# A change to a kernel

A Trainium2 kernel in raw Bass. Each change is traced through the code before it is run; then its result is given, and at the end why.

## The inputs

From the reference program:

~~~python
D_MODEL = 2048
BATCH = 1
SEQ = 128
DEPTH = 2
DEC_BATCH = 1
DEC_SEQ = 128
PAST_LEN = 128
GRID_W = 64
HEAD_DIM = 128
N_Q_HEADS = D_MODEL // HEAD_DIM
N_KV_HEADS = 4
Q_PER_KV = N_Q_HEADS // N_KV_HEADS
ATTN_WIDTH = N_Q_HEADS * HEAD_DIM
KV_WIDTH = N_KV_HEADS * HEAD_DIM
WINDOW = 128
BLOCK = 128
ROPE_BASE = 10000.0
SSD_WIDTH = 2 * D_MODEL
SSD_HEADDIM = 64
N_SSD_HEADS = SSD_WIDTH // SSD_HEADDIM
D_STATE = 128
N_SSD_GROUPS = 8
HEADS_PER_GROUP = N_SSD_HEADS // N_SSD_GROUPS
SSD_CHUNK = 128
D_CONV = 5
BC_WIDTH = N_SSD_GROUPS * D_STATE
CONV_WIDTH = SSD_WIDTH + 2 * BC_WIDTH
EPS = 1e-6
IN_SPLITS = (ATTN_WIDTH, KV_WIDTH, KV_WIDTH, ATTN_WIDTH, CONV_WIDTH, SSD_WIDTH, N_SSD_HEADS, N_SSD_HEADS, D_MODEL, D_MODEL)
IN_WIDTH = 19584
kernel_name = 'bidir_ssd_swa_hybrid_dit_step'
~~~

The reference program's inputs, by name, type and shape:

~~~text
x_prompt: float32 [1, 128, 2048]
x_sample: float32 [1, 128, 2048]
c: float32 [1, 2048]
cache_k: float32 [1, 2, 128, 4, 128]
cache_v: float32 [1, 2, 128, 4, 128]
state_ssm_fwd: float32 [1, 2, 64, 64, 128]
state_ssm_bwd: float32 [1, 2, 64, 64, 128]
c_ctx: float32 [2048]
norm_g: float32 [2, 2048]
w_mod: float32 [2, 2048, 6144]
b_mod: float32 [2, 6144]
w_in: float32 [2, 2048, 19584]
conv_w: float32 [2, 5, 6144]
conv_b: float32 [2, 6144]
attn_sink: float32 [2, 16]
a_log_fwd: float32 [2, 64]
a_log_bwd: float32 [2, 64]
dt_bias_fwd: float32 [2, 64]
dt_bias_bwd: float32 [2, 64]
d_skip: float32 [2, 64]
ssd_norm_g: float32 [2, 4096]
w_pa: float32 [2, 2048, 2048]
w_ps: float32 [2, 4096, 2048]
w_out: float32 [2, 2048, 2048]
final_norm_g: float32 [2048]
~~~

## The kernel

This version passes the check below. Parts that the changes do not touch are left out, as marked.

~~~python
from contextlib import ExitStack
import concourse.bass as bass
from concourse import mybir
F32 = mybir.dt.float32
F32R = mybir.dt.float32r
ACT = mybir.ActivationFunctionType
ALU = mybir.AluOpType
AX_X = mybir.AxisListType.X
P = 128
D_MODEL = 2048
DEPTH = 2
TOK = 128
# ... lines 13 to 17 left out
HP = 64
NH = SSD_WIDTH // HP
NG = 8
HG = NH // NG
D_STATE = 128
BC_WIDTH = NG * D_STATE
# ... lines 24 to 27 left out
KT = D_MODEL // P
# ... lines 29 to 36 left out
PH_BC = PH_DT + 1
PH_SSD = PH_BC + 4
PH_PS = PH_SSD + 2 * NG
# ... lines 40 to 43 left out
CHUNKS = PH_OUT + 4
U_BC = 0
U_SSD = U_BC + 2
U_PS = U_SSD + NG
# ... lines 48 to 51 left out
USES = U_OUT + 2
PHASES = 9
NQ = 17
K_ID, K_U, K_L, K_COS, K_SIN, K_MOD, K_SEL, K_WIDTH = 0, 128, 256, 384, 512, 640, 648, 712
# ... lines 56 to 59 left out
MOD_CHUNKS = tuple((layer, col) for layer in range(DEPTH) for col in range(6))
# ... lines 61 to 64 left out
    L, lc = divmod(c, CHUNKS)
# ... lines 66 to 70 left out
def raw_tiles():
    after, m = {}, GROUP_TILES
    for layer in range(DEPTH):
        base = 8 * layer * CHUNKS
# ... lines 75 to 103 left out
def raw_order():
    of_half, of_tile, n = [], {}, 0
    for half in range(8 * DEPTH * CHUNKS):
# ... lines 107 to 113 left out
HOLDS = dict([(n, ("half", i)) for i, n in enumerate(LOAD_OF_HALF)] + [(n, ("tile", i)) for i, n in LOAD_OF_TILE.items()])
def constants():
    import numpy as np
    k = np.zeros((P, K_WIDTH), np.float32)
    t = np.arange(P)
    k[:, K_ID:K_ID + P] = np.eye(P)
# ... lines 120 to 122 left out
    freqs = (np.float32(10000.0) ** (-np.arange(half, dtype=np.float32) / np.float32(half))).astype(np.float32)
    for sec, pos in enumerate((t // 64, t % 64)):
        ang = pos.astype(np.float32)[:, None] * freqs[None, :]
        for hf, sign in enumerate((-1.0, 1.0)):
            at = sec * 64 + hf * 32
            k[:, K_COS + at:K_COS + at + 32] = np.cos(ang)
            k[:, K_SIN + at:K_SIN + at + 32] = sign * np.sin(ang)
# ... lines 130 to 143 left out
    def wait(self, n=None):
        self.eng.wait_ge(self.sem, self.n if n is None else n)
    def reset(self):
        if self.n:
            self.eng.wait_ge(self.sem, self.n)
            self.eng.sem_clear(self.sem)
            self.n = 0
def layout(inputs):
    import numpy as np
    def halves(w):
        depth, rows, cols = w.shape
        return w.reshape(depth, rows // 256, 2, P, cols // N, N).transpose(0, 4, 1, 3, 2, 5).reshape(depth, cols // N, rows // 256, P, 2 * N)
    given = {k: np.asarray(v) for k, v in inputs.items()}
    w_in, w_mod = given["w_in"], given["w_mod"]
    given["w_in"] = halves(np.concatenate([w_in[:, :, :C_DT], w_in[:, :, C_GA:]], axis=2))
    given["w_dt"] = w_in[:, :, C_DT:C_GA].reshape(DEPTH, 1, D_MODEL // 256, 2, P, 2 * NH).transpose(0, 1, 2, 4, 3, 5)\
        .reshape(DEPTH, 1, D_MODEL // 256, P, 4 * NH)
    for name in ("w_ps", "w_pa", "w_out"):
        given[name] = halves(given[name])
# ... lines 163 to 168 stand in the diff
    with ExitStack() as ctx:
        def sb(name, shape, dt=F32):
            return ctx.enter_context(nc.sbuf_tensor(name, shape, dt))
        def sem(name):
            return ctx.enter_context(nc.semaphore(name))
        x_dram = nc.dram_tensor("x_scratch", (2, TOK, D_MODEL), F32).ap()
        gate_dram = nc.dram_tensor("gate_scratch", (2, D_MODEL), F32).ap()
        hT_h = sb("hT_h", [P, KT, 256], F32R)
        hT_l = sb("hT_l", [P, KT, 256], F32R)
        with nc.sbuf_tensor("Zt", [P, Z_SLOTS, MOD_N], F32) as place:
            Zt = place
        Z = sb("Z", [P, 2, 32, 256], F32R)
        yT_h, yT_l = Z[:, 0], Z[:, 1]
        aT_h, aT_l = Z[:, 0, 0:16], Z[:, 0, 16:32]
        mT_h, mT_l = Z[:, 1, 0:16], Z[:, 1, 16:32]
        raw = sb("raw", [P, SLOTS, 2 * N])
        w_h = sb("w_h", [P, 4, 2, N], F32R)
        w_l = sb("w_l", [P, 4, 2, N], F32R)
        X = sb("X", [P, 4096])
        x2 = X[:].rearrange("p (s n) -> p s n", s=2)
        xc = X[:, 0:1024]
        xt = X[:, 1024:2048].rearrange("p (s n) -> p s n", s=2)
        y = X[:, 2048:3072].rearrange("p (s n) -> p s n", s=2)
        zs = X[:, 3072:4096].rearrange("p (s n) -> p s n", s=2)
        arena = sb("arena", [P, 9472])
        used_to = [0]
        def part(n, at=None):
            at = used_to[0] if at is None else at
            used_to[0] = at + n
            assert used_to[0] <= 9472
# ... lines 199 to 211 stand in the diff
            return BCX[:, q:q + 2, :].rearrange("p d (s n) -> p d s n", s=2)
        def Bt(q):
            return BC[:, NG + q, 0:P]
        h32 = [part(1024, 1024 * i) for i in range(4)]
        sq_dump = part(512, 512)
        rows = part(512, 4096).rearrange("p (t n) -> p t n", t=4)
        arow, dtb = [part(2 * NH) for _ in range(2)]
        xT = part(4096, 5376)
        xn = part(4096, 5376).rearrange("p (s n) -> p s n", s=2)
        dtz, dte, dtu, dtd, dtv, dtT = [part(256, 5376 + 256 * i) for i in range(6)]
        kT = part(1536, 0).rearrange("p (g b n) -> p g b n", g=4, b=3)
        vA = part(1536).rearrange("p (b n) -> p b n", b=3)
        qt = part(1024).rearrange("p (s n) -> p s n", s=2)
        qT = part(1024).rearrange("p (s h n) -> p s h n", s=2, h=4)
        Pc = part(512).rearrange("p (h n) -> p h n", h=4)
        Pl = part(1024).rearrange("p (h n) -> p h n", h=4)
        kraw = Pc.rearrange("p h n -> p (h n)")
        PT = part(1536).rearrange("p (b n) -> p b n", b=3)
        rtmp = PT[:, 0]
        zaT = part(1024)
        sg = part(1024, 8448).rearrange("p (s n) -> p s n", s=2)
        m32 = part(1024, 0).rearrange("p (s n) -> p s n", s=2)
        gb = [part(1024, 1024 + 1024 * i).rearrange("p (s n) -> p s n", s=2) for i in range(2)]
        xch = [part(1024, 3072 + 1024 * i).rearrange("p (s n) -> p s n", s=2) for i in range(2)]
        fng = part(2048, 5376)
        sel32 = part(NH, 4864)
        modg = part(512, 0).rearrange("p (t n) -> p t n", t=2)
        gbias = part(512).rearrange("p (t n) -> p t n", t=2)
        cst = sb("cst", [P, K_SEL])
        ident, Umat, Lmat = cst[:, K_ID:K_ID + P], cst[:, K_U:K_U + P], cst[:, K_L:K_L + P]
        one = cst[0:P, K_U + P - 1:K_U + P]
        sel = sb("sel", [P, NH], F32R)
        cond = sb("cond", [P, KT, 32])
        modcol = sb("modcol", [P, DEPTH, 3, KT])
# ... lines 246 to 256 left out
        PM = ctx.enter_context(nc.psum_tensor("PM", [P, 4, 512], F32))
        A = ctx.enter_context(nc.psum_tensor("A", [P, 4, 512], F32))
# ... lines 259 to 267 left out
        act_chain, dve_chain, pool_chain = sem("act_chain"), sem("dve_chain"), sem("pool_chain")
        S = {}
        def s_(name):
            if name not in S:
                S[name] = sem(name)
            return S[name]
        me = [None]
        DMA = 16
# ... lines 276 to 289 left out
        def hi_half(act, c, i, n=N):
# ... lines 291 to 294 left out
            act.activation(w_h[:, k % RING, :, 0:n], half_raw(k, n), ACT.Copy).then_inc(hi_ready, 1)
# ... lines 296 to 300 left out
        def mm_half(pe, c, i, kind, banks, hi, lo, last=7):
# ... lines 302 to 309 left out
            for kk in range(2):
                kt, wh = 2 * i + kk, w_h[:, k % RING, kk, :]
                if kind == "tok":
# ... lines 313 to 322 left out
            for kk in range(2):
                kt, wl = 2 * i + kk, w_l[:, k % RING, kk, :]
                if kind == "tok":
# ... lines 326 to 351 left out
        def mod_evac(act, q):
            act.wait_ge(mod_used, KT * (q + 1))
            act.wait_ge(s_("modsb_read"), q)
            act.activation(modsb[:], A[:, 3, 0:256], ACT.Copy).then_inc(s_("mod_evac"), 1)
        def cols_out(q):
            return A[:, 0, 0:16] if q == 0 else A[:, 3, 256:272] if q < 4 else A[:, 2, 0:16]
        def mod_cols(pe, q):
            pe.wait_ge(s_("mod_evac"), q + 1)
            pe.wait_ge(s_("modsb_read"), q)
            for c in range(2):
                mm = pe.matmul(cols_out(q)[:, c * 8:(c + 1) * 8], modsb[:, c * P:(c + 1) * P], cst[:, K_MOD:K_MOD + 8],
# ... lines 363 to 387 left out
        def wait_alone(eng, semaphore, value):
            eng.wait_ge(semaphore, value)
            eng.sem_inc(wait_passed, 1)
# ... lines 391 to 396 left out
        def span(start, n):
            return slice(start, start + n) if isinstance(start, int) else bass.ds(start, n)
# ... lines 399 to 409 left out
        def _(sp):
            at = [0]
            def load(src):
# ... lines 413 to 415 left out
                sp.dma_start(raw[:, n % SLOTS, 0:src.shape[-1]], src).then_inc(raw_loaded[n % SLOTS], DMA)
# ... lines 417 to 437 left out
            sp.dma_start(cst[:], a["cst"][:, 0:K_SEL]).then_inc(s_("const_loaded"), DMA)
            for m in range(KT):
                tile_to_z(m)
            for L in range(DEPTH):
                base = L * CHUNKS
                for g in range(4):
                    for i in (2 * g, 2 * g + 1):
                        half(L, base + PH_DT, i, a["w_dt"], 0)
# ... lines 446 to 449 left out
                for g in range(NG):
                    chunk(L, base + PH_SSD + g * 2, a["w_in"], B_XBC + g)
                    chunk(L, base + PH_SSD + g * 2 + 1, a["w_in"], B_ZS + g)
# ... lines 453 to 475 left out
        def _(pe):
# ... lines 477 to 480 left out
            def halves(c, kind, par, use, hi, lo, steps, first=0, n_halves=8):
                bank_wait(pe, par, use)
                for i in range(n_halves):
                    mm_half(pe, c, i, kind, pair(par), hi, lo, last=n_halves - 1)
                    tiles_behind(K(c, i))
                    for step in steps.get(first + i, ()):
                        step()
            def transpose(out, in_):
                return pe.transpose(out, in_, ident[0:in_.shape[0], 0:in_.shape[0]])
# ... lines 490 to 498 left out
            def layer(L, more):
                base, ub = L * CHUNKS, L * USES
# ... lines 501 to 509 left out
                def x_T(q):
# ... lines 511 to 519 left out
                    src = xn if L else x2
                    for t in range(4):
                        for s in range(2):
                            mm = transpose(x_banks(q)[:, t // 2, (t % 2) * 256 + s * P:(t % 2) * 256 + (s + 1) * P],
                                           src[:, s, (4 * q + t) * P:(4 * q + t + 1) * P])
# ... lines 525 to 548 left out
                for at in range(8 * FIRST):
# ... lines 550 to 558 left out
                    if at == 2:
                        bank_wait(pe, 1, ub + U_BC)
                    if at == 4:
                        bank_wait(pe, 0, ub + U_BC)
                    mm_half(pe, c, i, "ch" if lc else "dt", bc_banks(lc - 1) if lc else A[:, 0:1, :], hT_h, hT_l)
# ... lines 564 to 585 left out
                    fp32(A[:, 3, 0:256].rearrange("p (d s n) -> p d s n", d=2, s=2)[:, 1], Lmat, SA[:, 10:12, :], False)
                    fp32(A[:, 3, 256:384].rearrange("p (d n) -> p d n", d=2), one.to_broadcast([P, P]),
                         SA[:, 8:12:2, :], False).then_inc(s_("acs_ready"), 1)
                    for ds in range(4):
                        for w in range(2):
                            mm = fp32(A[NH * w:NH * w + NH, 0, ds * P:(ds + 1) * P], SA[:, 8 + ds, :], (Umat, Lmat)[ds // 2], ds == 0)
                    mm.then_inc(s_("acsT_done"), 1)
                halves(base + PH_BC + 3, "ch", 1, ub + U_BC + 1, hT_h, hT_l, {3: [log_decays]})
                end_phase(pe)
                def cb(q):
                    if q == 0:
                        pe.wait_ge(s_("conv_silu"), L * 12 + 3)
                        pe.wait_ge(s_("H_ready"), L + 1)
                        pe.wait_ge(s_("tail_ready"), L + 1)
                    if q == 4:
                        pe.wait_ge(s_("conv_silu"), L * 12 + 4)
                    if q >= 4:
                        pe.wait_ge(s_(("cb_even", "cb_odd")[q % 2]), L * 4 + (q - 4) // 2 + 1)
# ... lines 604 to 624 stand in the diff
                    mm = pe.matmul(b, sel[:, q * HG + h:q * HG + h + 1].to_broadcast([P, P]), H[:].rearrange("p d s n -> p (d s n)"),
# ... lines 626 to 632 stand in the diff
                        mm = fp32(A[:, d, :], BC[:, NG + q, P:256], ST[:, d, :], True)
                    mm.then_inc(s_("yoff_done"), 1)
                def xt_T(q):
                    pe.wait_ge(s_("xc_ready"), L * NG + q + 1)
                    pe.wait_ge(bank_free[1], ub + U_SSD + q + 2)
                    for s in range(2):
                        for t in range(4):
                            mm = transpose(PM[:, 2 + s, t * P:(t + 1) * P], xc[:, t * 256 + s * P:t * 256 + (s + 1) * P])
                    mm.then_inc(s_("xt_T"), 1)
                def y_diag(q, h):
                    if h == 0:
                        pe.wait_ge(s_("yoff_read"), L * NG + q + 1)
                        pe.wait_ge(s_("xt_ready"), L * NG + q + 1)
                    pe.wait_ge(s_("M_ready"), (L * NG + q) * HG + h + 1)
                    for s in range(2):
                        mm = fp32(A[:, s, h * HP:(h + 1) * HP], E[h % 4][:, 0, s, :], xt[:, s, h * HP:(h + 1) * HP], h == 0)
                    mm.then_inc(s_("y_part"), 1)
                def y_T(q):
# ... lines 651 to 660 left out
                def final_states(q):
                    pe.wait_ge(s_("exp_done"), (L * NG + q) * HG + HG)
                    pe.wait_ge(s_("xw_ready"), L * NG + q + 1)
                    for d in range(2):
                        for t in range(4):
                            mm = fp32(A[:, 2 + d, t * P:(t + 1) * P], xw[:, d, t * P:(t + 1) * P], Bt(q), t == 0)
                    mm.then_inc(s_("stf_done"), 1)
                def banks_back(q):
                    pe.wait_ge(s_("xt_ready"), L * NG + q + 1)
                    if q:
                        pe.wait_ge(s_("yT_read"), L * NG + q)
                def ssd_steps(q):
                    st = {0: [], 1: [lambda: y_start(q)], 2: [lambda: xt_T(q)], 11: [lambda: final_states(q)]}
                    if q:
                        st[4] = [lambda: y_T(q - 1)]
                    for h in range(HG):
                        st[h] = [lambda h=h: decay(q, h)] + st.get(h, [])
                        st[4 + h] = st.get(4 + h, []) + [lambda h=h: y_diag(q, h)]
# ... lines 679 to 688 stand in the diff
                end_phase(pe)
                def y_ready(n):
                    pe.wait_ge(s_("yT_read"), L * NG + n + ONE)
                def ps_body(j, steps):
                    halves(base + PH_PS + j * 3, "tok", 0, ub + U_PS + j, hT_h, hT_l, steps)
                    halves(base + PH_PS + j * 3 + 1, "tok", 1, ub + U_PS + j, yT_h, yT_l, steps, first=8, n_halves=16)
                st = ssd_steps(NG - 1)
                st[18] = [lambda: y_T(NG - 1)]
                st[21] = [lambda: y_ready(NG)]
                ps_body(0, st)
                for j in range(1, 4):
                    ps_body(j, {})
                end_phase(pe)
                def k_T():
                    if L == 0:
                        pe.wait_ge(s_("modsb_read"), 7)
                    pe.wait_ge(s_("k_ready"), L + 1)
                    pe.wait_ge(s_("kv_loaded"), (L + 1) * 2 * DMA)
                    for b, src in enumerate((kraw, qt[:, 1], qt[:, 0])):
                        for h in range(N_KV):
                            mm = transpose(A[:, b, h * P:(h + 1) * P], src[:, h * P:(h + 1) * P])
                    mm.then_inc(s_("k_T"), 1)
                halves(base + PH_KV, "tok", 0, ub + U_KV, hT_h, hT_l, {5: [lambda: mod_cols(pe, 6)]} if L == 0 else {})
                halves(base + PH_KV + 1, "tok", 1, ub + U_KV, hT_h, hT_l, {7: [k_T]})
# ... lines 713 to 722 left out
                def scores(g):
# ... lines 724 to 726 left out
                    kTg = kT[:, span(g, 1), :, :].rearrange("p g b n -> p (g b n)")
# ... lines 728 to 747 left out
                def q_body(g, steps):
                    st = dict(steps)
                    st[13] = [lambda: q_scores(g)]
                    halves(base + PH_Q + g * 2, "tok", 0, ub + U_Q + g, hT_h, hT_l, st)
                    halves(base + PH_Q + g * 2 + 1, "ch", 1, ub + U_Q + g, hT_h, hT_l, st, first=8)
# ... lines 753 to 767 left out
                def pa_body(j, steps):
                    c = base + PH_PA + j * 2
                    halves(c, "tok", 0, ub + U_PA + j, hT_h, hT_l, steps)
                    halves(c + 1, "tok", 1, ub + U_PA + j, aT_h, aT_l, steps, first=8)
# ... lines 772 to 784 left out
                for j in range(4):
# ... lines 786 to 792 left out
                    halves(base + PH_OUT + j, "tok", j % 2, ub + U_OUT + j // 2, mT_h, mT_l, st)
                end_phase(pe)
            for layer_index in range(0, DEPTH - 1):
                layer(layer_index, True)
            layer(DEPTH - 1, False)
        @block.scalar
        def _(act):
# ... lines 800 to 802 left out
            def halves(c, steps, first=0, n_halves=8, n=N):
                for i in range(n_halves):
                    hi_half(act, c, i, n)
                    for step in steps.get(first + i, ()):
                        step()
            for s, v in enumerate((a["c_ctx"], a["c"][0])):
# ... lines 809 to 814 left out
            act.activation(modcol[:].rearrange("p l w k -> p (l w k)"), A[:, 1, 0:96], F.Copy).then_inc(s_("modcol_ready"), 1)
# ... lines 816 to 831 left out
            def layer(L, more):
                base = L * CHUNKS
                def params():
                    act.wait_ge(s_("rows_T"), L + 1)
                    act.activation(chw[:], A[:, 3, 0:320], F.Copy).then_inc(s_("chw_ready"), 1)
                    act.wait_ge(s_("small_loaded"), (L + 1) * 5 * DMA)
                    act.activation(arow, arow, F.Exp).then_inc(s_("arow_exp"), 1)
                def h_hi(q):
                    act.wait_ge(s_("h32_ready"), L * 4 + q + 1)
                    act.activation(hT_h[:, 4 * q:4 * q + 4].rearrange("p k n -> p (k n)"), h32[q], F.Copy)\
                        .then_inc(s_("hT_hi"), 1)
                def xT_copy(q):
                    act.wait_ge(s_("xn_T"), q + 1)
                    act.activation(xT[:, q * 1024:(q + 1) * 1024], x_banks(q).rearrange("p b n -> p (b n)"), F.Copy)\
                        .then_inc(s_("xT_copied"), 1)
                def dt_copy():
                    chunk_done(act, base + PH_DT)
                    act.activation(dtT, A[:, 0, 0:256], F.Copy).then_inc(s_("dt_copied"), 1)
# ... lines 850 to 870 left out
                def H_hi():
                    act.wait_ge(s_("acsT_done"), L + 1)
                    act.activation(H[:].rearrange("p d s n -> p (d s n)"), A[:, 0, :], F.Copy).then_inc(s_("H_hi"), 1)
# ... lines 874 to 880 left out
                if L == 0:
# ... lines 882 to 889 left out
                    act.activation(sel[:], sel32, F.Copy).then_inc(s_("const_cast"), 1)
                    h_hi(0)
                    for g in range(3):
                        st[8 * g + 6] = [lambda g=g: mod_evac(act, g + 1)]
                        st[8 * g + 7] = [lambda g=g: h_hi(g + 1)]
                else:
                    st[3] = [lambda: squares_x(3, L * 4), lambda: h_hi(0)]
                    st[4] = [lambda: h_hi(1)]
                    st[5] = [lambda: h_hi(2), lambda: mod_evac(act, 10)]
                    st[6] = [lambda: h_hi(3)]
                for at in range(8 * FIRST):
                    g, (lc, ii) = at // 8, divmod(at % 8, 2)
                    hi_half(act, base + lc, 2 * g + ii, N if lc else 2 * NH)
                    for step in st.get(at, ()):
                        step()
                end_phase(act)
                end_phase(act)
                halves(base + PH_BC + 3, st, first=32)
                def cb_odd(q):
# ... lines 909 to 917 stand in the diff
                        act.wait_ge(s_("yz_ready"), L * NG + q)
                    act.activation(zs[:], PM[:, 2:4, :], F.Silu).then_inc(bank_free[1], 1)
                def xt_evac(q):
                    act.wait_ge(s_("xt_T"), L * NG + q + 1)
                    if q:
                        act.wait_ge(s_("yD_ready"), L * NG + q)
                    act.activation(xt[:], PM[:, 2:4, :], F.Copy).then_inc(s_("xt_ready"), 1)
                def exp(q, h):
                    G = L * NG + q
                    act.wait_ge(s_("decay_done"), G * HG + h + 1)
                    if h >= 4:
                        act.wait_ge(s_("y_part"), G * HG + h - 3)
                    e = E[h % 4]
                    for d in range(2):
                        for s in range(2):
                            ins = act.activation(e[:, d, s, :], A[:, 2 + h % 2, (2 * d + s) * P:(2 * d + s + 1) * P],
                                                 F.Relu, scale=-1.0, bias=SA[:, 2 * d + s, q * HG + h:q * HG + h + 1])
                    ch.link(ins)
                    ch.wait()
                    act.activation(e, e, F.Exp, scale=-1.0).then_inc(s_("exp_done"), 1)
                def y_hi(q):
                    act.wait_ge(s_("yT_done"), L * NG + q + 1)
                    src = A[:, 0:2, :] if q == NG - 1 else PM[:, 2:4, :]
                    for t in range(4):
                        mm = act.activation(yT_h[:, q * 4 + t, :], src[:, t // 2, (t % 2) * 256:(t % 2 + 1) * 256], F.Copy,
                                            scale=chw[:, 288 + q * 4 + t:289 + q * 4 + t])
                    mm.then_inc(s_("y_hi"), 1)
                def stores(q):
                    act.wait_ge(s_("stf_done"), L * NG + q + 1)
                    act.activation(xw[:], A[:, 2:4, :], F.Copy).then_inc(s_("st_stored"), 1)
                def squares(q):
                    act.wait_ge(s_("yz_ready"), L * NG + q + 1)
                    for s in range(2):
                        if s:
                            ch.wait()
                        ch.link(act.activation(E[0].rearrange("p d s n -> p (d s n)"), y[:, s], F.Square, accum_out=ss[:, s:s + 1]))
# ... lines 954 to 960 stand in the diff
                        st[6] = st[6] + [lambda: y_hi(q - 1)]
                    return st
                def conv(g):
                    chunk_done(act, base + PH_SSD + g * 2)
                    act.wait_ge(s_("chw_ready"), L + 1)
                    act.wait_ge(s_("conv_silu"), L * 12 + 4 + g)
                    if g:
                        act.wait_ge(s_("xt_T"), L * NG + g)
                    for t in range(4):
                        mm = act.activation(xc[:, t * 256:(t + 1) * 256].rearrange("p (s n) -> p s n", s=2),
                                            psum_sub(pair(0), t), F.Identity,
                                            bias=taps(5, 4 * g + t), scale=taps(2, 4 * g + t))
                    mm.then_inc(s_("conv_center"), 1)
                def silu(g):
                    act.wait_ge(s_("conv_done"), L * 12 + 4 + g + 1)
                    ins = act.activation(xc, xc, F.Silu)
                    ins.then_inc(s_("xc_ready"), 1)
                    act.wait_ge(s_("xc_ready"), L * NG + g + 1)
                    act.sem_inc(s_("conv_silu"), 1)
                def ssd_body(g, steps):
                    st = {k: list(v) for k, v in steps.items()}
# ... lines 982 to 985 left out
                    halves(base + PH_SSD + g * 2, st)
                    halves(base + PH_SSD + g * 2 + 1, st, first=8)
                    ch.reset()
                ssd_body(0, {0: [decays], 3: [lambda: center(3)], 5: [lambda: bc_silu(3), lambda: end_phase(act)], 8: [lambda: cb_odd(1)], 10: [lambda: cb_odd(3)],
                             12: [lambda: cb_odd(5)], 14: [lambda: cb_odd(7)]})
# ... lines 991 to 993 left out
                def sigmoid(c, use):
                    chunk_done(act, c)
                    act.wait_ge(s_("sg_used"), L * 8 + use)
                    act.wait_ge(s_("y_part"), (L + 1) * NG * HG)
# ... lines 998 to 1000 left out
                def ps_body(j, steps):
                    st = {k: list(v) for k, v in steps.items()}
# ... lines 1003 to 1005 left out
                    halves(base + PH_PS + j * 3 + 1, st, first=8, n_halves=16)
# ... lines 1007 to 1016 left out
                def k_evac():
                    after_phase(act, L, 5)
                    chunk_done(act, base + PH_KV)
                    act.activation(qt[:, 0], PM[:, 0], F.Copy).then_inc(s_("kc_ready"), 1)
                def kT_evac():
                    act.wait_ge(s_("k_T"), L + 1)
                    act.activation(kT[:].rearrange("p g b n -> p b g n"),
                                   A[:, 0:3, :].rearrange("p b (g n) -> p b g n", g=4), F.Copy).then_inc(s_("kT_ready"), 1)
                    chunk_done(act, base + PH_KV + 1)
                    act.wait_ge(s_("kv_loaded"), (L + 1) * 2 * DMA)
                    act.activation(vA[:, 2], PM[:, 2], F.Copy)
                    act.activation(vA[:, 1], PM[:, 3], F.Copy).then_inc(bank_free[1], 1)
# ... lines 1029 to 1033 left out
                def q_evac(g):
                    chunk_done(act, base + PH_Q + g * 2)
                    act.wait_ge(s_("q_T"), L * 4 + g + ONE)
                    act.activation(qt[:, 0], PM[:, 0], F.Copy).then_inc(s_("qc_ready"), 1)
                def qT_evac(g):
                    act.wait_ge(s_("q_T"), L * 4 + g + 1 + ONE)
                    act.wait_ge(s_("scores_done"), L * 4 + g + ONE)
                    act.activation(qT[:].rearrange("p s h n -> p s (h n)"), A[:, 0:2, :], F.Copy).then_inc(s_("qT_ready"), 1)
# ... lines 1042 to 1051 left out
                def attn_steps(q):
                    G = L * 4 + q
                    def pT_evac():
                        act.wait_ge(s_("p_T"), G + 1 + ONE)
                        act.activation(PT[:], A[:, 0:3, :], F.Copy).then_inc(s_("PT_ready"), 1)
# ... lines 1057 to 1059 left out
                    def a_hi():
                        act.wait_ge(s_("a_read"), G + 1 + ONE)
                        act.activation(aT_h[:, span(q * 4, 4), :],
                                       zaT.rearrange("p (k n) -> p k n", k=4), F.Copy).then_inc(s_("a_hi"), 1)
                    return {1: [lambda: qT_evac(q)], 3: [lambda: soft(q)], 7: [pT_evac], 10: [a_hi]}
                def q_body(g, steps):
                    st = {k: list(v) for k, v in steps.items()}
                    st[11] = [lambda: q_evac(g)]
                    halves(base + PH_Q + g * 2, st)
                    halves(base + PH_Q + g * 2 + 1, st, first=8)
# ... lines 1070 to 1073 left out
                def m_hi(q):
                    act.wait_ge(s_("m_T"), L * 4 + q + 1 + ONE)
                    act.activation(mT_h[:, span(q * 4, 4), :],
                                   m_banks(q).rearrange("p b (k n) -> p (b k) n", k=2), F.Copy).then_inc(s_("m_hi"), 1)
                def pa_body(j, steps):
                    c = base + PH_PA + j * 2
                    st = {k: list(v) for k, v in steps.items()}
                    st[11] = [lambda: sigmoid(c, j + 4)] + st.get(11, [])
                    halves(c, st)
                    halves(c + 1, st, first=8)
# ... lines 1084 to 1105 left out
            for layer_index in range(0, DEPTH - 1):
                layer(layer_index, True)
            layer(DEPTH - 1, False)
            squares_x(3, DEPTH * 4)
            act.wait_ge(s_("rstd_ready"), DEPTH + 1)
            act.wait_ge(s_("xg_ready"), 3)
            for t in range(2):
                act.activation(x2[:, 1, 768 * t:768 * (t + 1)], x2[:, 1, 768 * t:768 * (t + 1)], F.Copy, scale=rstd[:, 1:2])\
                    .then_inc(s_("y_act"), 1)
        @block.vector
        def _(dve):
            me[0] = "dve"
            ch = Chain(dve, dve_chain)
            def halves(c, steps, first=0, n_halves=8, n=N):
                for i in range(n_halves):
                    lo_half(dve, c, i, n)
                    for step in steps.get(first + i, ()):
                        step()
# ... lines 1124 to 1130 left out
            def rope(src, out):
                x = src.rearrange("p (h c f w) -> p h c f w", h=4, c=2, f=2)
                cos = cst[:, K_COS:K_COS + P].rearrange("p (c f w) -> p c f w", c=2, f=2)
                sin = cst[:, K_SIN:K_SIN + P].rearrange("p (c f w) -> p c f w", c=2, f=2)
                r = rtmp.rearrange("p (h c f w) -> p h c f w", h=4, c=2, f=2)
                ov = out.rearrange("p (h n) -> p h n", h=4)
                tt(ov, src.rearrange("p (h n) -> p h n", h=4),
                   cst[:, K_COS:K_COS + P].unsqueeze(1).to_broadcast([P, 4, P]), ALU.mult)
# ... lines 1139 to 1146 left out
            def conv_taps(banks, tile, freed, which=(0, 1, 3, 4)):
# ... lines 1148 to 1151 left out
                for j in which:
                    d = j - 2
                    lo_, hi_ = max(0, -d), TOK - max(0, d)
                    for t, (acc, u) in enumerate(at):
# ... lines 1156 to 1170 left out
            def resid(L, j, par):
# ... lines 1172 to 1177 left out
                tt(x2[:, :, span(j * (2 * N) + par * N, N)], gb[par][:], xch[par][:], ALU.add).then_inc(s_("xnew"), 1)
            def layer(L, more):
                base, ub = L * CHUNKS, L * USES
# ... lines 1181 to 1188 left out
                def h(q):
# ... lines 1190 to 1193 left out
                    for t in range(4):
                        for s in range(2):
                            at = t * 256 + s * P
                            kt = 4 * q + t
                            src = x_banks(q)[:, t // 2, at % 512:at % 512 + P] if L else xT[:, q * 1024 + at:q * 1024 + at + P]
                            ins = dve.tensor_scalar(h32[q][:, at:at + P], src, mcol[:, s, 1, kt:kt + 1], mcol[:, s, 0, kt:kt + 1],
                                                    ALU.mult, ALU.add)
                    ins.then_inc(s_("h32_ready"), 1)
                def h_lo(q):
                    dve.wait_ge(s_("hT_hi"), L * 4 + q + 1)
                    hs = hT_h[:, 4 * q:4 * q + 4].rearrange("p k n -> p (k n)")
                    tt(hT_l[:, 4 * q:4 * q + 4].rearrange("p k n -> p (k n)"), h32[q], hs.bitcast(F32), ALU.subtract)\
# ... lines 1206 to 1237 left out
                def conv_bc(k, half):
# ... lines 1239 to 1242 left out
                    if half:
                        dve.wait_ge(bank_free[par], ub + U_BC + use + 2)
# ... lines 1245 to 1298 left out
                halves(base + PH_BC + 3, st, first=32)
                ch.reset()
                def cb_even(q):
                    dve.wait_ge(s_("cb_done"), L * NG + q + 1)
                    dve.tensor_copy(BC[:, q, :], A[:, q % 4, 0:256])
                    dve.tensor_copy(Bt(q), A[:, q % 4, 256:384]).then_inc(s_("cb_even"), 1)
                def masked(q):
                    if q == 0:
                        dve.wait_ge(s_("cb_even"), L * 4 + 4)
                        dve.wait_ge(s_("cb_odd"), L * 4 + 4)
                    for d, mask in enumerate((Umat, Lmat)):
                        ins = tt(CBm(q)[:, d], CB(q), mask.unsqueeze(1).to_broadcast([P, 2, P]), ALU.mult)
                    ch.link(ins)
                def M(q, h):
                    dve.wait_ge(s_("exp_done"), (L * NG + q) * HG + h + 1)
                    if h == 0:
                        ch.wait()
                    e = E[h % 4]
                    ev = e.rearrange("p d s n -> p (d s) n")
                    ch.link(tt(ev, ev, SA[:, 4:8, q * HG + h].unsqueeze(2).to_broadcast([P, 4, P]), ALU.mult))
# ... lines 1319 to 1322 left out
                def y_off(q):
                    dve.wait_ge(s_("yoff_done"), L * NG + q + 1)
                    hv = "p (h n) -> p h n"
                    for d, to in enumerate((yo, yo_b)):
                        ins = tt(to.rearrange(hv, h=HG), A[:, d, :].rearrange(hv, h=HG),
                                 SA[:, 14 + d, q * HG:(q + 1) * HG].unsqueeze(2).to_broadcast([P, HG, HP]), ALU.mult)
# ... lines 1329 to 1331 left out
                def add_y(q):
                    G = L * NG + q
                    dve.wait_ge(s_("yD_ready"), G + 1)
                    dve.wait_ge(s_("y_part"), G * HG + HG)
# ... lines 1336 to 1339 left out
                    dve.wait_ge(bank_free[1], ub + U_SSD + q + 2)
# ... lines 1341 to 1346 left out
                def y_lo(q):
                    dve.wait_ge(s_("y_hi"), L * NG + q + 1)
                    src = A[:, 0:2, :] if q == NG - 1 else PM[:, 2:4, :]
                    for t in range(4):
                        ins = dve.scalar_tensor_tensor(out=yT_l[:, q * 4 + t, :], in0=src[:, t // 2, (t % 2) * 256:(t % 2 + 1) * 256],
# ... lines 1352 to 1354 left out
                def ssd_steps(q):
# ... lines 1356 to 1359 left out
                    for h in range(HG):
# ... lines 1361 to 1366 left out
                def conv_2(g):
                    conv_taps(pair(0), 4 * g, bank_free[0], (3, 4))
                    dve.wait_ge(bank_free[0], ub + U_SSD + g + 2)
                    dve.sem_inc(s_("conv_done"), 1)
                def ssd_body(g, steps):
                    st = {k: list(v) for k, v in steps.items()}
                    st[11] = [lambda: conv_1(g)] + st.get(11, [])
                    st[12] = [lambda: conv_2(g)] + st.get(12, [])
                    halves(base + PH_SSD + g * 2, st)
                    halves(base + PH_SSD + g * 2 + 1, st, first=8)
                    ch.reset()
                ssd_body(0, {2: [decay_dt], 4: [lambda: conv_bc(3, 0), lambda: conv_bc(3, 1)], 5: [lambda: end_phase(dve)], 7: [lambda: cb_even(0)], 9: [lambda: cb_even(2)],
                             11: [lambda: cb_even(4)], 13: [lambda: cb_even(6)]})
# ... lines 1380 to 1382 left out
                def gate_s(q):
# ... lines 1384 to 1386 left out
                    cs = span(q * N, N)
# ... lines 1388 to 1391 left out
                def ps_body(j, steps):
                    halves(base + PH_PS + j * 3, steps)
                    halves(base + PH_PS + j * 3 + 1, steps, first=8, n_halves=16)
# ... lines 1395 to 1431 left out
                def maxima(g):
# ... lines 1433 to 1437 left out
                    sk = sink[:, span(g * 4, 4)]
# ... lines 1439 to 1454 left out
                def attn_steps(q):
                    G = L * 4 + q
                    def a_mul():
                        dve.wait_ge(s_("o_done"), G + 1 + ONE)
                        dve.wait_ge(bank_free[1], ub + U_Q + q + 2)
# ... lines 1460 to 1464 left out
                        sl = span(q * 4, 4)
# ... lines 1466 to 1468 left out
                def q_body(g, steps):
                    st = {k: list(v) for k, v in steps.items()}
                    st[12] = [lambda: q_rope(g)]
                    halves(base + PH_Q + g * 2, st)
                    halves(base + PH_Q + g * 2 + 1, st, first=8)
# ... lines 1474 to 1483 left out
                def merge(q):
# ... lines 1485 to 1491 left out
                    cs = span(q * N, N)
                    tt(m32[:], m32[:], x2[:, :, cs], ALU.add).then_inc(s_("m_ready"), 1)
                def m_lo(q):
                    dve.wait_ge(s_("m_hi"), L * 4 + q + 1)
                    sl = span(q * 4, 4)
                    tt(mT_l[:, sl, :], m_banks(q).rearrange("p b (k n) -> p (b k) n", k=2), mT_h[:, sl, :].bitcast(F32),
                       ALU.subtract).then_inc(s_("mT_ready"), 1)
                def pa_body(j, steps):
                    c = base + PH_PA + j * 2
                    halves(c, steps)
                    halves(c + 1, steps, first=8)
# ... lines 1503 to 1526 left out
            for layer_index in range(0, DEPTH - 1):
                layer(layer_index, True)
            layer(DEPTH - 1, False)
            x_rstd(DEPTH + 1)
# ... lines 1531 to 1539 left out
        def _(pool):
            me[0] = "pool"
            ch = Chain(pool, pool_chain)
            for L in range(DEPTH):
# ... lines 1544 to 1547 left out
            for s, v in enumerate((a["x_prompt"][0], a["x_sample"][0])):
                pool.dma_start(x2[:, s], v).then_inc(s_("x_loaded"), DMA)
            pool.dma_start(sel32, a["cst"][:, K_SEL:K_WIDTH]).then_inc(s_("masks_loaded"), DMA)
# ... lines 1551 to 1561 left out
            def layer(L, more):
                after_phase(pool, L, 0)
                if L == 0:
                    wait_alone(pool, s_("mod_evac"), 4)
                cv = a["conv_w"][L].rearrange("j (t c) -> (j t) c", c=P)
                pool.dma_start(rows[0:120, 0], cv[0:120, :]).then_inc(s_("rows_loaded"), DMA)
                pool.dma_start(rows[0:120, 1], cv[120:240, :]).then_inc(s_("rows_loaded"), DMA)
                pool.dma_start(rows[0:48, 2], a["conv_b"][L].rearrange("(t c) -> t c", c=P)).then_inc(s_("rows_loaded"), DMA)
                pool.dma_start(rows[48:80, 2], a["ssd_norm_g"][L].rearrange("(t c) -> t c", c=P)).then_inc(s_("rows_loaded"), DMA)
                def bcast(v, n):
                    return v.unsqueeze(0).to_broadcast([P, n])
                for d, (al, db) in enumerate((("a_log_fwd", "dt_bias_fwd"), ("a_log_bwd", "dt_bias_bwd"))):
                    pool.dma_start(arow[:, d * NH:(d + 1) * NH], bcast(a[al][L], NH)).then_inc(s_("small_loaded"), DMA)
                    pool.dma_start(dtb[:, d * NH:(d + 1) * NH], bcast(a[db][L], NH)).then_inc(s_("small_loaded"), DMA)
                pool.dma_start(SA[:, 16, :], bcast(a["d_skip"][L], NH)).then_inc(s_("small_loaded"), DMA)
                pool.dma_start(sink[:], bcast(a["attn_sink"][L], N_Q)).then_inc(s_("sink_loaded"), DMA)
                ch.reset()
                end_phase(pool)
                end_phase(pool)
                end_phase(pool)
# ... lines 1582 to 1590 stand in the diff
                    if q:
                        wait_alone(pool, s_("st_out"), G * DMA)
                        wait_alone(pool, s_("st_out_b"), G * DMA)
                    for d in range(2):
                        ins = pool.tensor_tensor(xw[:, d].rearrange(hv, h=HG), xt[:, 0].rearrange(hv, h=HG),
                                                 SA[:, 12 + d, q * HG:(q + 1) * HG].unsqueeze(2).to_broadcast([P, HG, HP]), ALU.mult)
                    ins.then_inc(s_("xw_ready"), 1)
                    if q:
                        wait_alone(pool, s_("yT_done"), G)
                    for s in range(2):
                        ins = pool.tensor_tensor(y[:, s].rearrange(hv, h=HG), xt[:, s].rearrange(hv, h=HG),
# ... lines 1602 to 1608 stand in the diff
                        dst = o[st][0, L, span(q * HG, HG)].rearrange("h r n -> (h r) n").rearrange("(t p) n -> p t n", p=P)
                        pool.dma_start(dst, xw[:, d].rearrange("p (t n) -> p t n", t=4)).then_inc(s_(("st_out", "st_out_b")[d]), DMA)
                    rms(G + 1, SSD_WIDTH // NG, "yss_ready", "yrstd_ready")
                    ch.reset()
                load_states(0)
                for g in range(NG):
                    ssd_group(g)
                wait_alone(pool, s_("st_out"), (L + 1) * NG * DMA)
                wait_alone(pool, s_("st_out_b"), (L + 1) * NG * DMA)
                end_phase(pool)
                for half in range(2):
                    for j in range(4):
                        col = 2 * D_MODEL + half * MOD_N + j * 256
                        pool.dma_start(gbias[32 * j:32 * j + 2, half], a["b_mod"][L, col:col + 256].unsqueeze(0).to_broadcast([2, 256]))\
                            .then_inc(s_("gbias_loaded"), DMA)
                for half in range(2):
                    wait_alone(pool, s_("modsb_read"), (4 if L == 0 else 10) + half + 1)
                    for j in range(4):
# ... lines 1627 to 1671 left out
                    x_store(3)
                if more:
                    wait_alone(pool, s_("x_stored"), (L + 1) * 8 * DMA)
                end_phase(pool)
            for layer_index in range(0, DEPTH - 1):
                layer(layer_index, True)
            layer(DEPTH - 1, False)
            wait_alone(pool, s_("y_out"), 6 * DMA)
_INS = ["x_prompt", "x_sample", "c", "cache_k", "cache_v", "state_ssm_fwd", "state_ssm_bwd", "c_ctx", "norm_g", "w_mod",
        "b_mod", "w_in", "conv_w", "conv_b", "attn_sink", "a_log_fwd", "a_log_bwd", "dt_bias_fwd", "dt_bias_bwd", "d_skip",
        "ssd_norm_g", "w_pa", "w_ps", "w_out", "final_norm_g"]
_OUTS = [("y_prompt", (1, TOK, D_MODEL)), ("y_sample", (1, TOK, D_MODEL)),
         ("k_out", (1, DEPTH, TOK, N_KV, HEAD_DIM)), ("v_out", (1, DEPTH, TOK, N_KV, HEAD_DIM)),
         ("state_f_out", (1, DEPTH, NH, HP, D_STATE)), ("state_b_out", (1, DEPTH, NH, HP, D_STATE))]
def kernel(**inputs):
    import numpy as np
    import concourse.bacc as bacc
    from concourse.bass_utils import run_bass_kernel_spmd
# ... lines 1690 to 1696 stand in the diff
    o = {n: nc.dram_tensor(f"out_{n}", s, F32, kind="ExternalOutput").ap() for n, s in _OUTS}
    build(nc, a, o)
    r = run_bass_kernel_spmd(nc, [arrays], core_ids=[0])
    return tuple(r.results[0][f"out_{n}"] for n, _ in _OUTS)
~~~

## The check

Each version is built for the chip and then run in the instruction-level simulator with its race detector on. The run must end, and the outputs must be finite and agree with the reference within bounds. A version can fail by a data race, a semaphore race, a deadlock, NaN or inf, wrong values, a read of memory that it has not written, or a refusal by the build. The simulator fills memory that was never written with NaN and refuses most reads of bytes that still belong to an earlier tile.

## Change 1, to the kernel above

~~~diff
--- before.py
+++ after.py
@@ -163,6 +163,8 @@
     shift, scale, gate = [w_mod[:, :, i * D_MODEL:(i + 1) * D_MODEL].reshape(DEPTH, D_MODEL, -1, n) for i, n in enumerate((N, N, MOD_N))]
     columns = np.concatenate([np.concatenate([shift, scale], axis=3), gate], axis=2)
     given["w_mod"] = columns.reshape(DEPTH, KT, P, 6, MOD_N).transpose(0, 3, 1, 2, 4)
+    both = np.stack([given["state_ssm_fwd"][0], given["state_ssm_bwd"][0]], axis=1)
+    given["states"] = both.reshape(DEPTH, 2, NG, HG * HP, D_STATE).transpose(0, 2, 4, 1, 3).reshape(DEPTH, NG, D_STATE, 2 * HG * HP)
     given["cst"] = constants()
     return given
 def build(nc, a, o):
@@ -199,13 +201,11 @@
             return arena[:, at:at + n]
         BCX = part(4352, 0).rearrange("p (t n) -> p t n", n=256)
         BC = BCX[:, 1:17]
-        E = [part(512).rearrange("p (d s n) -> p d s n", d=2, s=2) for _ in range(2)]
+        E = [part(512).rearrange("p (d s n) -> p d s n", d=2, s=2) for _ in range(4)]
         xw = part(1024).rearrange("p (d n) -> p d n", d=2)
         ST = part(1024).rearrange("p (d n) -> p d n", d=2)
         yo = part(512)
         yo_b = part(512)
-        stload = part(1024).rearrange("p (d t n) -> p d t n", d=2, t=4)
-        E += [stload[:, i].rearrange("p t n -> p (t n)").rearrange("p (d s n) -> p d s n", d=2, s=2) for i in range(2)]
         def CB(q):
             return BC[:, q, :].rearrange("p (s n) -> p s n", s=2)
         def CBm(q):
@@ -604,21 +604,14 @@
                     for s in range(2):
                         fp32(A[:, q % 4, s * P:(s + 1) * P], BC[:, q, s * P:(s + 1) * P], BC[:, NG + q, s * P:(s + 1) * P], s == 0)
                     fp32(A[:, q % 4, 256:384], BC[:, q, 0:P], ident, False).then_inc(s_("cb_done"), 1)
-                def states_T(q):
-                    if q == 0:
-                        pe.wait_ge(s_("cb_even"), L * 4 + 4)
-                        pe.wait_ge(s_("cb_odd"), L * 4 + 4)
-                    else:
-                        pe.wait_ge(s_("st_stored"), L * NG + q)
-                    pe.wait_ge(s_("st_loaded"), (L * NG + q + 1) * 2 * DMA)
-                    for d in range(2):
-                        for t in range(4):
-                            mm = transpose(A[:, 2 + d, t * P:(t + 1) * P], stload[:, d, t])
-                    mm.then_inc(s_("stT_done"), 1)
                 def decay(q, h):
                     if h == 0:
                         pe.wait_ge(s_("H_ready"), L + 1)
-                        pe.wait_ge(s_("ST_ready"), L * NG + q + 1)
+                        if q == 0:
+                            pe.wait_ge(s_("cb_even"), L * 4 + 4)
+                            pe.wait_ge(s_("cb_odd"), L * 4 + 4)
+                        else:
+                            pe.wait_ge(s_("st_stored"), L * NG + q)
                     if h >= 2:
                         pe.wait_ge(s_("exp_done"), (L * NG + q) * HG + h - 1)
                     b = A[:, 2 + h % 2, :]
@@ -626,7 +619,7 @@
                                    start=True, stop=True, skip_group_check=True)
                     mm.then_inc(s_("decay_done"), 1)
                 def y_start(q):
-                    pe.wait_ge(s_("ST_ready"), L * NG + q + 1)
+                    pe.wait_ge(s_("st_loaded"), (L * NG + q + 1) * DMA)
                     if q:
                         pe.wait_ge(s_("y_read"), L * NG + q)
                     for d in range(2):
@@ -679,10 +672,8 @@
                     st[7] = st[7] + [lambda: banks_back(q)]
                     return st
                 def ssd_body(g, steps):
-                    st = dict(steps)
-                    st[14] = [lambda: states_T(g)]
-                    halves(base + PH_SSD + g * 2, "ch", 0, ub + U_SSD + g, hT_h, hT_l, st)
-                    halves(base + PH_SSD + g * 2 + 1, "tok", 1, ub + U_SSD + g, hT_h, hT_l, st, first=8)
+                    halves(base + PH_SSD + g * 2, "ch", 0, ub + U_SSD + g, hT_h, hT_l, steps)
+                    halves(base + PH_SSD + g * 2 + 1, "tok", 1, ub + U_SSD + g, hT_h, hT_l, steps, first=8)
                 ssd_body(0, {4 + q: [lambda q=q: cb(q)] for q in range(NG)})
                 for g in range(1, NG):
                     ssd_body(g, ssd_steps(g - 1))
@@ -909,9 +900,6 @@
                     act.wait_ge(s_("cb_done"), L * NG + q + 1)
                     act.activation(BC[:, q, :], A[:, q % 4, 0:256], F.Copy)
                     act.activation(Bt(q), A[:, q % 4, 256:384], F.Copy).then_inc(s_("cb_odd"), 1)
-                def ST_copy(q):
-                    act.wait_ge(s_("stT_done"), L * NG + q + 1)
-                    act.activation(ST[:], A[:, 2:4, :], F.Copy).then_inc(s_("ST_ready"), 1)
                 def z_silu(q):
                     chunk_done(act, base + PH_SSD + q * 2 + 1)
                     if q:
@@ -954,7 +942,7 @@
                     ch.wait()
                     act.activation(sm[:, 0, 0:2], ss[:], F.Copy).then_inc(s_("yss_ready"), 1)
                 def ssd_steps(q):
-                    st = {0: [lambda: ST_copy(q)], 1: [lambda: z_silu(q)], 3: [lambda: xt_evac(q)], 13: [lambda: stores(q)]}
+                    st = {1: [lambda: z_silu(q)], 3: [lambda: xt_evac(q)], 13: [lambda: stores(q)]}
                     for h in range(HG):
                         st[2 + h] = [lambda h=h: exp(q, h)] + st.get(2 + h, [])
                     if q:
@@ -1582,9 +1570,7 @@
                 after_phase(pool, L, 3)
                 hv = "p (h n) -> p h n"
                 def load_states(q):
-                    for d, st in enumerate(("state_ssm_fwd", "state_ssm_bwd")):
-                        src = a[st][0, L, span(q * HG, HG)].rearrange("h r n -> (h r) n").rearrange("(t p) n -> p t n", p=P)
-                        pool.dma_start(stload[:, d], src).then_inc(s_("st_loaded"), DMA)
+                    pool.dma_start(ST.rearrange("p d n -> p (d n)"), a["states"][L, q]).then_inc(s_("st_loaded"), DMA)
                 def ssd_group(q):
                     G = L * NG + q
                     wait_alone(pool, s_("xt_ready"), G + 1)
@@ -1602,7 +1588,7 @@
                                                  SA[:, 16, q * HG:(q + 1) * HG].unsqueeze(2).to_broadcast([P, HG, HP]), ALU.mult)
                     ins.then_inc(s_("yD_ready"), 1)
                     if q < NG - 1:
-                        wait_alone(pool, s_("y_part"), G * HG + HG)
+                        wait_alone(pool, s_("yoff_done"), G + 1)
                         load_states(q + 1)
                     wait_alone(pool, s_("st_stored"), G + 1)
                     for d, st in enumerate(("state_f_out", "state_b_out")):
@@ -1690,7 +1676,7 @@
     nc = bacc.Bacc("TRN2", target_bir_lowering=False, num_devices=1, dynamic_dma_scratch_size=8192)
     arrays, a = {}, {}
     inputs = layout(inputs)
-    for name in _INS + ["w_dt", "cst"]:
+    for name in [n for n in _INS if not n.startswith("state_ssm")] + ["states", "w_dt", "cst"]:
         v = np.ascontiguousarray(inputs[name])
         arrays[f"in_{name}"] = v
         a[name] = nc.dram_tensor(f"in_{name}", v.shape, F32, kind="ExternalInput").ap()
~~~

### Trace

1. The hunks in order.
- Layout: `given["states"]` is added, shape (DEPTH, NG, 128, 1024).
- Arena: `E` gets four parts. `stload` and the two `E` views on it go. `xw`, `ST`, `yo` and `yo_b` move.
- PE: `states_T` goes. `decay` at h=0 takes the `cb_even`/`cb_odd` or `st_stored` waits instead of `ST_ready`.
- PE: `y_start` waits `st_loaded` at (L*NG+q+1)*16.
- PE `ssd_body` loses step 14.
- ACT: `ST_copy` and its step 0 go, and with them `stT_done` and `ST_ready`.
- Pool: `load_states` becomes one DMA into `ST`. Its guard changes from `y_part` to `yoff_done`.
- Input list: the two state tensors are replaced by `states`.

2. Layout. The stack on axis 1 gives (2, 2, 64, 64, 128). The reshape gives (L, d, g, 512, 128), and transpose (0,2,4,1,3) gives (L, g, 128, d, 512). Row n, column d*512+r therefore holds state r, element n. The old path loaded rows r = t*128+p and transposed each t block into column t*128+p of `A[:, 2+d]`, which gives the same [n, r]. Both sides of the DMA are 128 by 1024 F32, with no cast and no PSUM operand. The values agree, and the DMA is legal.

3. Arena addresses, in elements.
Before: `BCX` 0-4352, `E[0..1]` 4352-5376, `xw` 5376-6400, `ST` 6400-7424, `yo` 7424-7936, `yo_b` 7936-8448, `stload` with `E[2..3]` 8448-9472.
After: `E[0..3]` 4352-6400, `xw` 6400-7424, `ST` 7424-8448, `yo` 8448-8960, `yo_b` 8960-9472.
The total is 9472, so the assert `used_to[0] <= 9472` holds. Each later group starts with an explicit `at`, so `rows`, `xT`, `kT`, `sg` and the rest stay where they were. What changes is which buffer shares bytes with which.

4. Does early loading of `ST` hit live bytes? `load_states(0)` comes after `after_phase(pool, L, 3)`. The `dt*` parts cover 5376-6912, and `ST` starts at 7424, clear of them. `xT`/`xn` cover 5376-9472, so they overlapped the old DMA target at 8448 as well as the new one. That phase wait stands for both. `E[2]` and `E[3]` now lie on `dtz` to `dtd`, and `xw` lies on `dtv` and `dtT`. These are first written in body 1 (`exp(0, 2)` and the Pool multiply after `xt_ready`), while `decays` and `decay_dt` are steps 0 and 2 of body 0. On ACT its own `decays` comes earlier. DVE's dt work feeds `SA`, whose ready signal lies partly in left-out lines, and `decay` waits `H_ready`. No fault is shown here.

5. Do the `st_loaded` counts work? Each group adds 16. For L=0, q=0 the wait is 16; for q=7 it is 128; for L=1, q=0 it is 144. Pool issues load q+1 only after `wait_alone(pool, s_("yoff_done"), G + 1)`. `yoff_done` is on the last matmul that reads `ST`, and `y_start` waited for load q before it. No two loads are in flight together, so the Trainium skill's warning about DMAs sharing a semaphore (DMA: Bandwidth & Descriptors) does not bite. The write after read on `ST` is ordered too.

6. PSUM banks. `decay(q, 0)` writes bank 2. At q=0 the cb copies are finished through `cb_even` and `cb_odd` at L*4+4. At q=3, `st_stored` at L*NG+3 says that `stores(2)` has read banks 2 and 3, and ACT ran the exps before that. `y_start`, at step 1, follows `decay` at step 0 on the PE and writes banks 0 and 1. The cb waits cover q=0 and `y_read` covers later groups. Closed.

7. Could a removed wait deadlock or release too much? Pool no longer waits `y_part` before the load, because `E[2..3]` no longer share bytes with the load's target. The next line still waits `st_stored`. At q=5, y(5) is already written before the load, and the next y write waits `yT_done`. `yoff_done` needs only `decay`, the load and `y_read`, so no cycle forms. PE step 14 served no other purpose. Closed.

8. Next, `sg`, at 8448-9472, untouched by the diff. Its bytes were `stload`/`E[2..3]` and are now exactly `yo` and `yo_b`. `sigmoid` on ACT runs in the PS phase with `act.wait_ge(s_("sg_used"), L * 8 + use)` and `act.wait_ge(s_("y_part"), (L + 1) * NG * HG)`. The second wait guards the old alias: the last `y_diag` has read `E[3]`. Group 7's tail also runs in the PS phase, since `st = ssd_steps(NG - 1)` goes to `ps_body(0, st)`. Does `y_part` also cover the last read of `yo`?

9. `y_off(7)` writes `yo` and `yo_b` on DVE from `A[:, d, :]`. Their sum must enter `y`, and `y` receives its D term from Pool, signalled by `yD_ready`. `y_off` prints no wait for that, while `add_y` begins `dve.wait_ge(s_("yD_ready"), G + 1)` and `dve.wait_ge(s_("y_part"), G * HG + HG)`. The adds themselves are in lines 1336-1339, left out. By the dataflow, `yo` is consumed there. For L=0, q=7 the `y_part` value is 7*8+8 = 64, and ACT's sigmoid waits (0+1)*8*8 = 64. The same increment releases the DVE read of `yo`, 8448-8960, and the ACT write of it.

10. Could another order save it? `sg_used` at use 0 is met by the previous layer's uses and says nothing of `add_y(7)`. `squares(7)` on ACT waits `yz_ready`, which comes after `add_y`. If it preceded `sigmoid` in ACT's queue, the read would be covered. The placing lines, in 1007-1016, are left out. `pa_body` puts sigmoid first at step 11. An explicit `y_part` wait inside `sigmoid` would be idle if `squares(7)` came earlier, so it suggests that sigmoid 0 runs first. `z_silu(7)` waits only for group 6's `yz_ready`, and `y_hi(6)` concerns group 6 too. No printed ACT wait before sigmoid 0 covers DVE's group 7 read.

11. The remaining places. `yo` first written in body 1 overlaps old `xn` bytes, as the old `stload` did, behind the phase waits. The renamed input appears in the input list, and the only printed reader of the old names was `load_states`. `fng` and the attention parts belong to later phases.

12. Forecast: the state load, counts and PSUM banks hold. The one unordered pair is ACT's write of `sg` against DVE's read of `yo` in `add_y(7)`, both released by `y_part` = 64, already in layer 0. The detector should report a data race there. What stays open is the hidden placement of sigmoid 0 relative to `squares(7)`.

Verdict before the run: it fails with a data race (chance of passing: 17 in 100).

### Result

The version failed with a data race.

~~~text
RaceCondition: Single-core race (core 0)
READ(arena) without proper synchronization with prior op WRITE(arena) which is Activation instruction #678, but this READ is only synchronized with Activation instructions through #677.
Prior Instruction I-21892 : ACT Activation wait:S[y_part]>=64 out=[dt.float32@arena_set+8448:[[9472, 128], [1, 1024]]] in=[dt.float32@PM_set:[[2048, 128], [1, 1024]], 0, 1, 0] func=ActivationFunctionType.Sigmoid  update:S[sg_ready]++1
Current Instruction I-26713 : DVE TensorTensor wait:S[y_read]>=8 out=[dt.float32@X_set+2560:[[4096, 128], [1, 512]]] in=[dt.float32@X_set+2560:[[4096, 128], [1, 512]], dt.float32@arena_set+8448:[[9472, 128], [1, 512]]] op=AluOpType.add  update:S[dve_chain]++1
~~~

## Trying a fix

Steps 8 to 10 found it: Activation #678 is `sigmoid` writing `sg` (8448-9472) at `y_part` 64; the DVE add reads `yo` at 8448, waiting only `y_read` 8. The moved arena parts set it off. Bytes under `sg` must again belong to `E[2]` and `E[3]`, without moving `ST`.

~~~diff
--- before.py
+++ after.py
@@ -202,9 +202,10 @@
         BCX = part(4352, 0).rearrange("p (t n) -> p t n", n=256)
         BC = BCX[:, 1:17]
-        E = [part(512).rearrange("p (d s n) -> p d s n", d=2, s=2) for _ in range(4)]
+        E = [part(512).rearrange("p (d s n) -> p d s n", d=2, s=2) for _ in range(2)]
         xw = part(1024).rearrange("p (d n) -> p d n", d=2)
-        ST = part(1024).rearrange("p (d n) -> p d n", d=2)
         yo = part(512)
         yo_b = part(512)
+        ST = part(1024).rearrange("p (d n) -> p d n", d=2)
+        E += [part(512).rearrange("p (d s n) -> p d s n", d=2, s=2) for _ in range(2)]
         def CB(q):
             return BC[:, q, :].rearrange("p (s n) -> p s n", s=2)
~~~

`E[2]` and `E[3]` return to 8448-9472, where `y_part` 64 covers their last readers. `ST` stays at 7424, clear of the `dt*` parts, and the total stays 9472. `yo` and `yo_b` move to 6400-7424, over `dtv` and `dtT`; `y_off` follows `yoff_done`, hence the load behind phase 3. No wait is added, so no new deadlock. The risk is a later alias in left-out lines, or a second fault in layer 1 that the first one hid. Chance of passing: 87 in 100.

The patched version passed the check.

The run confirms that the new arena order, in which `sg` and `yo` share no bytes and no wait is added, passes the check; it was not run on a chip. The patch cures the fault, adds no order and keeps the whole change. No other printed place needs mending.

"waiting only `y_read` 8" is false of `add_y`: it also waits for `yD_ready` and `y_part`. "must again belong" is too strong: a wait in `sigmoid` for DVE's last read could order the pair too, if it closes no cycle.

## Why change 1 failed

A wait guards only the reads that come before the signal it counts. `y_part` is raised by `y_diag` on the PE after it has read `E`; `add_y` on DVE reads `yo` after that same signal. The rule comes from the code's addresses and waits.

In the passing kernel `yo` and `yo_b` were 7424-8448, clear of `sg`.

A chip would be exposed too: the Trainium skill's architecture page calls unsynchronised concurrent access to the same memory a real hazard. No run shows which wrong values a chip would produce.

The trace in hindsight. The forecast was right, and by the real cause. Steps 8 and 9 decided it.

Step 10 is false for layer 0 where it says `sg_used` "is met by the previous layer's uses". There the target is 0*8+0 = 0, so it needs no use at all.

Step 9 placed the read in left-out lines by dataflow, and step 10 guessed sigmoid's place before `squares(7)`. The message settles both as far as needed: the two accesses are unordered. It names only `yo`; whether `yo_b` conflicts too is left open, because the lines that read it are left out. The pass of the patched version supports the trace's closing of the state load, counts and banks in the simulator.

To carry over. When a change reorders parts of a shared arena, recompute every buffer's range, and for each later user at a fixed offset ask whether its existing waits cover the last read and the last write of the buffer now beneath it. Here `y_part` covered `E[2..3]` but not `yo`.
